# A change to a kernel

A Trainium2 kernel in raw Bass. Each change is traced through the code before it is run; then its result is given, and at the end why.

## The inputs

From the reference program:

~~~python
D_MODEL = 2048
BATCH = 1
SEQ = 256
DEPTH = 1
CTX_LEN = 256
GRID_W = 64
HEAD_DIM = 128
ATT_W = (3 * D_MODEL) // 4
N_Q_HEADS = ATT_W // HEAD_DIM
N_KV_HEADS = 4
Q_PER_KV = N_Q_HEADS // N_KV_HEADS
KV_W = N_KV_HEADS * HEAD_DIM
FNET_W = D_MODEL // 4
N_FNET_GROUPS = 4
FNET_GROUP = FNET_W // N_FNET_GROUPS
ROPE_THETA = 10000.0
ROPE_AXIS_DIM = HEAD_DIM // 2
ROPE_NFREQ = ROPE_AXIS_DIM // 2
Q_BLOCK = 128
EPS = 1e-6
OFF_Q = 0
OFF_K = OFF_Q + ATT_W
OFF_V = OFF_K + KV_W
OFF_ZA = OFF_V + KV_W
OFF_UB = OFF_ZA + ATT_W
OFF_ZB = OFF_UB + FNET_W
OFF_GA = OFF_ZB + FNET_W
OFF_GB = OFF_GA + D_MODEL
IN_W = OFF_GB + D_MODEL
R_ZA = 0
R_UB = OFF_UB - OFF_ZA
R_ZB = OFF_ZB - OFF_ZA
R_GA = OFF_GA - OFF_ZA
R_GB = OFF_GB - OFF_ZA
SB_HEADS = 16
SB_HEAD_DIM = 128
SB_BLOCK = 128
GDN_HEADS = 16
GDN_K_DIM = 128
GDN_V_DIM = 128
GDN_CONV = 4
GDN_CHUNK = 64
D_FF = -(-8 * D_MODEL // (3 * 256)) * 256
D_SB = SB_HEADS * SB_HEAD_DIM
D_GDN_K = GDN_HEADS * GDN_K_DIM
def setup_inputs(seed=0):
    out = dict(first_inputs(seed))
    for name, value in second_inputs(seed + 1).items():
        if name != "x":
            out[name + "_2"] = value
    return out
def setup_inputs(seed=0):
    import zlib
    import numpy as np
    out = dict(_drawn_inputs(seed))
    spreads = {}
    factors = {'ctx': 3.473,
     'b_ada': 8.0,
     'norm_g': 8.0,
     'q_norm_g': 8.0,
     'k_norm_g': 8.0,
     'final_g': 5.395,
     'b_mod_2': 2.756,
     'norm1_w_2': 8.0,
     'q_norm_w_2': 26.307,
     'k_norm_w_2': 28.749,
     'o_norm_w_2': 8.0,
     'norm2_w_2': 8.0}
    for name, (base, spread) in spreads.items():
        noise = np.random.default_rng([zlib.crc32(name.encode()), seed]).standard_normal(out[name].shape)
        drawn = base * np.exp(spread * noise) if base else spread * noise
        out[name] = __import__('jax').numpy.asarray(drawn.astype(out[name].dtype))
    for name, factor in factors.items():
        out[name] = (out[name] * factor).astype(out[name].dtype)
    return out
~~~

## The kernel

This version passes the check below. Parts that the changes do not touch are left out, as marked.

~~~python
import itertools
from collections import deque
from contextlib import ExitStack
import numpy as np
import concourse.bass as bass
from concourse import mybir
ACT = mybir.ActivationFunctionType
ALU = mybir.AluOpType
AX = mybir.AxisListType
F32 = mybir.dt.float32
F32R = mybir.dt.float32r
BF16 = mybir.dt.bfloat16
I32 = mybir.dt.int32
EPS = 1e-6
QS = 128 ** -0.5
NR, NH, NL = 7, 5, 4
HEADS = 5
S_PLACE = [(1, 1), (2, 2)] + [(j, p) for j in range(3, 9) for p in (2, 5)]
KV_FIRST = 7
S_LATE = 2
V_LATE, Z_LATE = 1, 1
R_Q, R_GATE, R_OUT, R_MIX, R_PROJ, R_FF = 1.08, 1.08, 1.0, 0.3, 1.0, 1.0
CALLS = 4
MARGIN = 1.2
FIRST_MARGIN = 0.3
AHEAD = 3
LOADS = 8
GROUPS = [(0, 1), (1, 1)] + [(k, 2) for k in range(2, 16, 2)]
# ... lines 29 to 31 left out
N_COLS = C_E32 + 32
M_SX, M_AX, M_SC, M_AC, M_GATE, M_MOD, M_A1, M_A2, M_ON, M_FG = 0, 1, 2, 3, 4, 5, 11, 12, 13, 14
K_ID, K_ONE, K_CT, K_ST, K_DFT, K_CS = 0, 128, 256, 512, 768, 1792
# ... lines 35 to 38 left out
    def __init__(self, handle):
        self.handle, self.value = handle, 0
    def add(self, n, when):
        self.value += n
        return [(self, self.value, when)]
def expected(tokens):
    return max((t[2] for t in tokens), default=0.0)
class Queue:
    def __init__(self, done, tail):
        self.ops, self.done, self.seen, self.time, self.tail = [], done, {}, 0.0, tail
    def wait(self, tokens):
        self.time = max(self.time, expected(tokens))
        for count, value, _ in tokens:
            if self.seen.get(count, 0) < value:
                self.seen[count] = value
                self.ops.append((count, value))
    def put(self, fn, needs, tell=True, cost=0.1):
        self.wait(needs)
        self.time += cost
        if not tell:
            self.ops.append(fn)
            return None
        count = self.done
        self.ops.append(lambda e: fn(e).then_inc(count.handle, 1))
        return count.add(1, self.time + self.tail)
    def mark(self):
        return [(self.done, self.done.value, self.time)]
    def play(self, e):
        for op in self.ops:
            if isinstance(op, tuple):
                e.wait_ge(op[0].handle, op[1])
            else:
                op(e)
class Store:
    def __init__(self, items, reserve=0):
        self.free = deque((x, []) for x in items)
        self.reserve = reserve
        self.leaving, self.left = [], []
    def take(self):
        while len(self.free) <= self.reserve:
            yield None
        return self.free.popleft()
    def give(self, item, tokens):
        to = self.left if any(item is x for x in self.leaving) else self.free
        to.append((item, tokens))
    def retire(self, items):
        self.leaving = items
        old, self.free = self.free, deque()
        for x in old:
            self.give(*x)
def block_kernel(nc, src, out):
    es = ExitStack()
    sem = lambda name: Count(es.enter_context(nc.semaphore(name)))
    base = 16512
    place = lambda name, shape, dtype, at: nc.alloc_sbuf_tensor_at(name, shape, dtype, offset=base + at)
    at = 0
    RAW = [place(f"raw{i}", [128, 1024], F32, at + 4096 * i) for i in range(NR)]
    at += 4096 * NR
    HI = [place(f"whi{i}", [128, 1024], F32R, at + 4096 * i) for i in range(NH)]
    at += 4096 * NH
    LO = [place(f"wlo{i}", [128, 1024], F32R, at + 4096 * i) for i in range(NL)]
    at += 4096 * NL
    a_h = at
    HL = place("act", [128, 2, 2, 16, 256], F32R, at)
    H, L = HL[:, 0, :, :, :], HL[:, 1, :, :, :]
    at += 65536
    a_c = at
    XC = place("xc", [128, 16, 512], F32, a_c)
    KT = place("k_t", [128, 4, 512], F32, a_c)
    V = place("v_tok", [128, 4, 512], F32, a_c + 8192)
    PB = [place(f"prob{i}", [128, 2, 512], F32, a_c + 16384 + 4096 * i) for i in range(2)]
    PTB = [place(f"prob_t{i}", [128, 4, 256], F32, a_c + 24576 + 4096 * i) for i in range(2)]
    MHL = place("m_act", [128, 2, 16, 256], F32R, a_c)
    MH, ML = MHL[:, 0, :, :], MHL[:, 1, :, :]
    XS = place("xs", [128, 16, 256], F32, a_h + 16384)
    TX2 = [place(f"tx2_{i}", [128, 512], F32, a_c + 2048 * i) for i in range(4)]
    TX = [place(f"tx{i}", [128, 256], F32, a_c + 8192 + 1024 * i) for i in range(8)]
    MA = place("merge_a", [128, 16, 256], F32, a_c)
    OB = place("out_b", [128, 16, 256], F32, a_c + 16384)
    HR = place("h_res", [128, 16, 256], F32, a_c + 16384)
    FHL = place("ff_act", [128, 2, 6, 256], F32R, a_c)
    FH, FL = FHL[:, 0, :, :], FHL[:, 1, :, :]
    at += 32768
    ACC = place("acc", [128, 2048], F32, at)
    CW = place("c_wide", [128, 16, 32], F32, at)
# ... lines 124 to 127 left out
    KB = place("kb", [128, 256], BF16, a_k + 1024 + 4 * (N_K2 - 256))
    at += 8192
    COLS = place("cols", [128, N_COLS], F32, at)
    at += 4 * N_COLS
    MOD = place("mod", [128, 16, 16], F32, at)
    at += 1024
    ONER = place("one_r", [128, 128], F32R, at + 384)
    CA = place("c_act", [128, 2, 16], F32, at + 256)
    TRIR = place("tri_r", [128, 128], F32R, at + 384 + 512)
    at += 384 + 1024
    BETA = place("beta", [128, 2, 16], F32, at)
    G = place("g", [128, 2, 16], F32, at + 128)
    GB = place("g_bias", [128, 3, 16], F32, at + 256)
    EA = place("ea", [128, 16], F32, at + 448)
    DTB = place("dtb", [128, 16], F32, at + 512)
    at += 576
    SM = [place(f"small{i}", [128, 8], F32, at + 32 * i) for i in range(32)]
    at += 1024
    SH = place("shift", [128, 16, 2], F32R, at)
# ... lines 147 to 150 left out
    def rounded(tile):
        return next(r for t, r in zip(T2 + TX2, T2R) if t is tile)
# ... lines 153 to 155 left out
    PS = [es.enter_context(nc.psum_tensor(f"ps{i}", [128, 512], F32)) for i in range(8)]
    spill = src["spill"]
    scratch = src["scratch"]
    PE, AC, DV, GP, SP = (Queue(sem(n), tail) for n, tail in
# ... lines 160 to 172 left out
    def k2(i, n=128):
        return K2[:, i - 256:i - 256 + n]
    def size(x):
        n = 1
        for d in x.shape[1:]:
            n *= d
        return n
    psum = lambda x: isinstance(x.tensor, bass.PSumTensorHandle)
    column = lambda x: x is not None and not isinstance(x, float)
    table = ["tanh"]
    def ln_table():
        if table[0] != "ln":
            table[0] = "ln"
            AC.put(lambda e: e.preload_act_table_set("natural_log_exp_and_others"), [], tell=False, cost=1.28)
    def act(o, i, func, needs, scale=1.0, bias=None, accum=None):
        kw = {"scale": scale}
        load = 0.0
        if func == ACT.Ln:
            ln_table()
        elif func == ACT.Tanh and table[0] != "tanh":
            table[0], load = "tanh", 1.29
        if bias is not None:
# ... lines 195 to 199 left out
    def copy(o, i, needs, scale=1.0):
        return act(o, i, ACT.Copy, needs, scale=scale)
    def copy_v(o, i, needs):
        return DV.put(lambda e: e.tensor_copy(o, i), needs, cost=0.07 + size(o) * (0.00104 if psum(i) else 0.00052))
    def tt(o, a, b, op, needs, q=None):
        return (q or DV).put(lambda e: e.tensor_tensor(o, a, b, op), needs, cost=max(0.4, size(o) * 0.0036) if q else 0.07 + size(o) * 0.00104)
    def ts(o, a, s1, op0, needs, s2=None, op1=None, q=None):
        cost = 0.4 if q else (0.07 + 0.06 * column(s1) + size(o) * (0.00104 if psum(a) else 0.00052))
        if op1 is None:
            return (q or DV).put(lambda e: e.tensor_scalar(o, a, s1, None, op0), needs, cost=cost)
        return (q or DV).put(lambda e: e.tensor_scalar(o, a, s1, s2, op0, op1), needs, cost=cost)
    def stt(o, a, s, b, op0, op1, needs, accum=None):
        kw = {} if accum is None else {"accum_out": accum}
        return DV.put(lambda e: e.scalar_tensor_tensor(o, a, s, b, op0, op1, **kw), needs,
                      cost=0.07 + size(o) * 0.00104 + 0.06 * column(s))
    def mm(o, w, x, start, stop, needs=(), tell=False, cost=None):
        cost = cost or 2 * max(0.107, size(o) / 1200) if x.dtype == F32 else cost or size(o) / 2265 + 0.005
        return PE.put(lambda e: e.matmul(o, w, x, start=start, stop=stop), needs, tell, cost)
    def flip(o, i, needs=(), tell=False):
        return PE.put(lambda e: e.transpose(o, i, ident), needs, tell, 0.109)
    def flip_blocks(o, i, needs):
        return DV.put(lambda e: e.transpose(o, i), needs, cost=0.1 + size(o) * 0.00104)
    def dma(o, i, count, needs=(), q=None):
        q = q or SP
        q.wait(needs)
        q.ops.append(lambda e: e.dma_start(o, i).then_inc(count.handle, 16))
        q.time += max(0.65, size(o) * 4 * 128 / 350e3)
        return count.add(16, q.time + 2.0)
    def lo_part(o, full, hi, needs):
        return tt(o, full, hi.bitcast(F32), ALU.subtract, needs)
    spare = [FIRST_MARGIN]
    def hop(tokens):
        if expected(tokens) > PE.time + 0.05:
            yield [(c, v, when - spare[0]) for c, v, when in tokens]
    def split(kt, s, full, needs, scale=1.0):
        h, l = s[0](kt), s[1](kt)
        yield from hop(needs)
        t = copy(h, full, needs, scale)
        yield from hop(t)
        if scale == 1.0:
            u = lo_part(l, full, h, needs + t)
        else:
            u = stt(l, full, scale, h.bitcast(F32), ALU.mult, ALU.subtract, needs + t)
        return t + u
    def mm_hi(u, w, rhs, first, needs):
        x, xh, xl = rhs
        if u.width == 512:
            mm(u.out, w, xl, first, False, needs)
            mm(u.out, w, xh, False, False)
        else:
            mm(both(u.bank[:, :]), w, x, first, False, needs)
    def mm_lo(u, w, rhs, last, needs, tell):
        o = u.out if u.width == 512 else u.bank[:, 256:512]
        return mm(o, w, rhs[1], False, last, needs, tell=tell)
    def join(bank, tok):
        x, f = yield from t1.take()
        yield from hop(tok + f)
        c = copy(x[:, :], bank[:, 0:256], tok + f)
        yield from hop(c)
        a = tt(x[:, :], x[:, :], bank[:, 256:512], ALU.add, c)
        banks.give(bank, a)
        return x, a
    pair = lambda j: (lambda kt: H[:, j, kt, :], lambda kt: L[:, j, kt, :])
    U, W = pair(0), pair(1)
    def rsqrt_cols(y, v, t, needs):
        k = ts(y.bitcast(I32), v.bitcast(I32), -0.5, ALU.mult, needs, float(0x5F3759DF), ALU.add, q=GP)
        for _ in range(3):
            k = tt(t, y, y, ALU.mult, k, q=GP)
            k = tt(t, t, v, ALU.mult, k, q=GP)
            k = ts(t, t, -0.5, ALU.mult, k, 1.5, ALU.add, q=GP)
            k = tt(y, y, t, ALU.mult, k, q=GP)
        return k
    def rsqrt_apart(y, v, w, needs):
        yield from hop(needs)
        r = yield from rsqrt_from(y, v, w, act(y, v, ACT.Ln, needs))
        return r
    def rsqrt_from(y, v, w, k):
        k = act(y, y, ACT.Exp, k, scale=-0.5)
        j = act(w, y, ACT.Square, k)
        yield j
        j = stt(w, v, -0.5, w, ALU.mult, ALU.mult, j)
        return stt(y, w, 1.5, y, ALU.add, ALU.mult, j + k)
    jobs = []
    def step():
        moved = False
        for j in list(jobs):
            if j[1] <= PE.time:
                try:
                    toks = next(j[0])
                    j[1] = expected(toks) + spare[0] if toks else PE.time
                    moved = moved or bool(toks)
                except StopIteration:
                    jobs.remove(j)
                    moved = True
        return moved
    def rest():
        if not step():
            later = [j[1] for j in jobs if j[1] > PE.time]
            if later:
                PE.time = min(later)
    def start(gen, n=0):
        for _ in range(n):
            next(gen)
        jobs.append([gen, 0.0])
    def result(gen):
        try:
            next(gen)
        except StopIteration as e:
            return e.value
    def settle():
        n = 0
        while jobs:
            rest()
            n += 1
            assert n < 9000, "jobs do not end"
    def grab_bank():
        n = 0
        while not banks.free:
            rest()
            n += 1
            assert n < 900, "no bank"
        return banks.free.popleft()
    banks.reserve = 1
    stream = []
    ring = {"hi": 0, "raw": 0}
    class Unit:
        def __init__(self, width, rhs, after, gate=None):
            self.width, self.rhs, self.after, self.gate = width, rhs, after, gate
            self.bank = None
        @property
        def out(self):
            return self.bank[:, :].rearrange("p (s t) -> p s t", s=2)
    def add(item):
        stream.append(item)
    def gemm(name, weights, pieces, rhs, after, width=256, kt0=0, gate=None):
        u = Unit(width, rhs, after, gate)
        k = 0
        n = sum(pieces)
        for p in pieces:
            add({"kind": "G", "src": weights(k, p), "cols": 128 * p, "unit": u,
                 "kts": list(range(k, k + p)), "last": n - 1, "kt0": kt0})
            k += p
        return u
    pe_free = {}
    raw_free = {}
    def issue(i):
        it = stream[i]
        if it["kind"] in "GSBM":
            r = ring["raw"]
            ring["raw"] += 1
            it["raw"] = r
            s = r % NR
            needs = raw_free[r - NR] if r >= NR else []
            dst = RAW[s][:, 0:it["cols"]]
            if "shape" in it:
                dst = dst.rearrange("p (a b) -> p a b", a=it["shape"])
            it["in"] = dma(dst, it["src"], raw_in[s], needs)
        elif it["kind"] == "L":
            it["run"]()
    def prepare(i):
        it = stream[i]
        kind = it["kind"]
        if kind in "GB":
            n = ring["hi"]
            ring["hi"] += 1
            it["n"] = n
            c = it["cols"]
            raw = RAW[it["raw"] % NR][:, 0:c]
            hi, lo = HI[n % NH][:, 0:c], LO[n % NL][:, 0:c]
            t = copy(hi, raw, it["in"] + (pe_free["hi", n - NH] if n >= NH else []))
            u = lo_part(lo, raw, hi, it["in"] + t + (pe_free["lo", n - NL] if n >= NL else []))
            it["hi"], it["lo"] = t, u
            raw_free[it["raw"]] = t + u
        elif kind == "M":
            kt, half = it["kt"], it["half"]
            raw = RAW[it["raw"] % NR][:, 0:1024]
            a = ACC[:, 1024 * half:1024 * half + 1024]
            w = CA[:, it["vec"], kt:kt + 1]
            key = ("acc", half)
            if kt == 0:
                t = ts(a, raw, w, ALU.mult, it["in"] + state.get(key, []) + state["c_act"])
            else:
                t = stt(a, raw, w, a, ALU.mult, ALU.add, it["in"] + state[key])
            state[key] = t
            raw_free[it["raw"]] = t
    state = {"start": True}
    def piece(it):
        kind = it["kind"]
        if kind == "G":
            run_gemm(it)
        elif kind == "X":
            it["run"]()
        elif kind in "SBF":
            it["pe"](it)
        if kind in "GSBF":
            step()
    def ready(rhs, kt):
        n = 0
        while True:
            x = rhs(kt)
            if x[1] is not None:
                return x
            rest()
            n += 1
            assert n < 2000, "operand is never queued"
    def run_gemm(it):
        u = it["unit"]
        n = it["n"]
        hi, lo = HI[n % NH], LO[n % NL]
        if u.bank is None:
            n_ = 0
            while u.gate and not u.gate():
                rest()
                n_ += 1
                assert n_ < 2000, "gate stays shut"
            u.bank, free = grab_bank()
            PE.wait(free)
        PE.wait(it["hi"])
        count = 0
        for j, kt in enumerate(it["kts"]):
            x, needs = ready(u.rhs, it["kt0"] + kt)
            mm_hi(u, hi[:, 128 * j:128 * j + 128], x, kt == 0, needs)
            count += 2
            if count >= CALLS:
                step()
                count = 0
        last = None
        for j, kt in enumerate(it["kts"]):
            x, needs = u.rhs(it["kt0"] + kt)
            w = lo[:, 128 * j:128 * j + 128]
            end = j == len(it["kts"]) - 1
            last = mm_lo(u, w, x, kt == it["last"], it["lo"], end)
            count += 1
            if count >= CALLS and not end:
                step()
                count = 0
        pe_free[("hi", n)] = pe_free[("lo", n)] = last
        if it["kts"][-1] == it["last"]:
            u.after(u.bank, last)
    def together(units, weights, **more):
        units = [Unit(*u) for u in units]
        out = []
        for k in range(0, 16, 4):
            out.append([{"kind": "B", "src": weights(i, 2, slice(128 * k, 128 * k + 512)), "shape": 2, "cols": 1024,
                         "pe": run_group, "units": units[i:i + 2], "kts": range(k, k + 4), **more}
                        for i in range(0, len(units), 2)])
        return out
    def run_group(it):
        n = it["n"]
        hi, lo = HI[n % NH], LO[n % NL]
        last = None
        at = 0
        for u in it["units"]:
            if it["kts"][0] == 0:
                u.bank, free = grab_bank()
                PE.wait(free)
            for kt in it["kts"]:
                x, needs = ready(u.rhs, kt)
                w = slice(at, at + 128)
                mm_hi(u, hi[:, w], x, kt == 0, needs + it["hi"])
                if "late" in it:
                    mm_shift(it["late"], it["units"].index(u), kt, hi[:, w], lo[:, w], it["lo"])
                last = mm_lo(u, lo[:, w], x, kt == 15, it["lo"], kt == it["kts"][-1])
                at += 128
                if kt != it["kts"][-1]:
                    step()
            if kt == 15:
                u.after(u.bank, last)
            step()
        pe_free[("hi", n)] = pe_free[("lo", n)] = last
        if "late" in it:
            for kt in it["kts"]:
                state["used", it["late"], kt] = last
            if kt == 15:
                start(shift_sums(it["late"], last))
    def mm_shift(name, i, kt, hi, lo, needs):
        if kt == 0 and i == 0:
            while ("shift", name) not in state:
                rest()
            state["sums", name], free = grab_bank()
            PE.wait(free + state["shift", name])
        o = state["sums", name][:, 2 * i:2 * i + 2]
        mm(o, hi, SH[:, kt, :], kt == 0 and i == 0, False, cost=0.06)
        mm(o, lo, SH[:, kt, :], False, kt == 15 and i == 1, needs, cost=0.06)
    def shift_sums(name, tok):
        sm, f = yield from small.take()
        yield from hop(tok + f)
        bank = state["sums", name]
        k = copy_v(sm[:, 0:4], bank[:, 0:4], tok + f)
        banks.give(bank, k)
        state["offset", name] = sm, tt(sm[:, 4:6], sm[:, 0:4:2], sm[:, 1:4:2], ALU.add, k)
    def join_late(name, i, bank, tok):
        x, a = yield from join(bank, tok)
        while ("root", name) not in state or ("offset", name) not in state:
            yield None
        r, k = state["root", name]
        sm, t = state["offset", name]
        yield from hop(a + k)
        a = tt(x[:, :], x[:, :], r, ALU.mult, a + k)
        yield from hop(a + t)
        a = act(x[:, :], x[:, :], ACT.Identity, a + t, bias=sm[:, 4 + i:5 + i])
        state["fixed", name] = state.get(("fixed", name), []) + [a]
        if len(state["fixed", name]) == 2:
            small.give(sm, a)
        return x, a
    def scaled(name, pair, n, x, slot, needs, free):
        while ("scale", name) not in state:
            yield None
        needs = needs + state["scale", name] + free
        a = MOD[:, slot, n:n + 1]
        yield from hop(needs)
        h = copy(pair[0](n), x, needs, scale=a)
        yield from hop(h)
        l = stt(pair[1](n), x, a, pair[0](n).bitcast(F32), ALU.mult, ALU.subtract, h)
        operand["raw " + name, n] = h + l
    def hasty(i, k):
        return state["start"] and k > max(i, 0) + 1 and stream[k]["kind"] == "B"
    def early(it):
        if it["kind"] == "B":
            return expected(it["in"]) <= PE.time and (ring["hi"] < NL or ("lo", ring["hi"] - NL) in pe_free)
        return it["kind"] == "S"
    def flow():
        n = len(stream)
        at = after = 0
        for i in range(-LOADS, n):
            while at <= min(i + LOADS, n - 1):
                if stream[at]["kind"] in "GSBM" and ring["raw"] >= NR and ring["raw"] - NR not in raw_free:
                    break
                issue(at)
                at += 1
            first = i >= 0 and stream[i]["kind"] == "X"
            if first:
                piece(stream[i])
            while after < n and (after <= i + AHEAD and not hasty(i, after) or after < at and early(stream[after])):
                prepare(after)
                after += 1
            if i >= 0 and not first:
                piece(stream[i])
        stream.clear()
    l_cols, l_k1, l_k2, l_misc, l_spill = (sem(n) for n in ("l_cols", "l_k1", "l_k2", "l_misc", "l_spill"))
    l_xc = [sem(f"l_xc{i}") for i in range(4)]
    def first_loads():
        state["cols"] = dma(COLS[:, :], src["cols"], l_cols)
    def act_c():
        cols = state["cols"]
        big, _ = t1.free.popleft()
        toks = []
        zero = GP.put(lambda e: e.memset(CW[:, :, :], 0.0), [], cost=0.6)
        for i, c in enumerate((C_C, C_CC, C_C2)):
            t = act(big[:, 16 * i:16 * i + 16], col(c, 16), ACT.Tanh, cols, scale=0.5)
            t = stt(big[:, 64 + 16 * i:80 + 16 * i], big[:, 16 * i:16 * i + 16], 1.0, col(c, 16), ALU.add, ALU.mult, t)
            f = big[:, 128 + 16 * i:144 + 16 * i]
            t = ts(f, big[:, 64 + 16 * i:80 + 16 * i], 0.5, ALU.mult, t)
            if i < 2:
                toks += copy(CW[:, :, i], f, t + zero)
            if i != 1:
                j = 0 if i == 0 else 1
                toks += copy(CA[:, j, :], f, t)
        state["c_act"] = toks
        t = tt(MOD[:, M_FG, :], col(C_FG, 16), col(C_FG, 16), ALU.mult, cols)
        ts(MOD[:, M_FG, :], MOD[:, M_FG, :], EPS, ALU.add, t)
        t1.give(big, toks)
    def s_pe(it):
        sec, j, kts = it["sec"], it["j"], it["kts"]
        c = 128 * GROUPS[j][1]
        if kts[0] == 0 and sec == 0:
            state["s_bank"], free = grab_bank()
            PE.wait(free + state["c_act"])
        bank = state["s_bank"]
        w = RAW[it["raw"] % NR]
        PE.wait(it["in"])
        for k, kt in enumerate(kts):
            q = kt % 4
            last = mm(bank[32 * q:32 * q + 32, c * sec:c * sec + c], CW[:, kt, :], w[:, c * k:c * k + c], kt < 4, kt >= 12,
                      tell=kt == kts[-1], cost=c / 2330)
        raw_free[it["raw"]] = state["acc", 0] = last
        if kts[-1] == 15 and sec == 1:
            start(s_cols(j, bank, last))
    def s_cols(j, bank, tok):
        k, n = GROUPS[j]
# ... lines 580 to 584 left out
        for sec in range(2):
            for b in range(n):
                x = n * sec + b
                last = mm(bank[:, 2 * x:2 * x + 2], rows[:, 128 * x:128 * x + 128], col(C_SEL, 2), True, True,
                          tell=sec == 1 and b == n - 1)
        t2.give(rows, last)
        yield from hop(last)
        toks = []
        for sec in range(2):
            for s in range(2):
                bias = col(C_BADA + 16 * (1 - sec) + k, n)
                i = bank[:, 2 * n * sec:2 * n * sec + 2 * n].rearrange("p (b s) -> p s b", s=2)[:, s, :]
                o = MOD[:, (M_AX, M_SX)[sec] + 2 * s, k:k + n]
                t = tt(o, i, bias, ALU.add, last)
                toks += t
                if sec == 0:
# ... lines 601 to 605 left out
        bank, f = yield from banks.take()
        PE.wait(f + state["k1"])
        for kt in range(16):
# ... lines 609 to 619 left out
        bank, t = state["squares"]
# ... lines 621 to 624 left out
        bank, f = yield from banks.take()
# ... lines 626 to 638 left out
    def tiles_of(j):
        return range(GROUPS[j][0], sum(GROUPS[j]))
    def scale_x(j):
        y, r = state["r_in"]
        for kt in tiles_of(j):
            state["xr", kt] = tt(XC[:, kt, :], XC[:, kt, :], y[:, :], ALU.mult, r)
        if j == len(GROUPS) - 1:
            t2.give(y, state["xr", 15])
    operand = {}
    def h_group(j):
# ... lines 649 to 653 left out
        for kt in (*tiles_of(j), None):
            made = []
            for s in range(2 if kt is not None else 0):
# ... lines 657 to 662 left out
                else:
                    t = act(u[:, :], x, ACT.Identity, f, scale=a, bias=b)
                made.append((kt, s, u, h, t))
            toks = []
            for kt_, s, u, h, t in late:
# ... lines 668 to 673 left out
            yield None
        if j < len(GROUPS) - 1:
            scale_x(j + 1)
        else:
            state["xc_read"] = toks
    def halves(x):
        return x, x[:, 0, :], x[:, 1, :]
    def rhs_u(kt):
        return halves(HL[:, :, 0, kt, :]), operand.get(("u", kt))
    def rhs_both(kt):
        return (None, H[:, :, kt, :], L[:, :, kt, :]), operand.get(("u", kt))
    kv_tok = {}
    def swap_halves(o, i, count, needs):
        dma(o[0:64, :], i[64:128, :], count, needs)
        return dma(o[64:128, :], i[0:64, :], count)
    def k_job(kv, bank, tok):
        sq, f = yield from t2.take()
# ... lines 691 to 700 left out
        bank, f = yield from banks.take()
# ... lines 702 to 731 left out
        bank, f = yield from banks.take()
# ... lines 733 to 740 left out
    def silu_job(key, bank, tok, late=None):
        x, a = yield from (join_late(*late, bank, tok) if late else join(bank, tok))
        w, f = yield from t1.take()
        yield from hop(a)
        a = act(w[:, :], x[:, :], ACT.Tanh, a + f, scale=0.5)
        yield from hop(a)
        a = stt(x[:, :], w[:, :], 1.0, x[:, :], ALU.add, ALU.mult, a)
        t1.give(w, a)
        gate_tile[key] = x, a
    def q_job(h, bank, tok):
# ... lines 751 to 760 left out
        bank, f = yield from banks.take()
# ... lines 762 to 801 left out
        for x in range(2):
            bank, f = yield from banks.take()
            PE.wait(f)
            for y_ in range(2):
                for i in range(2):
                    kt = 2 * x + y_
                    t = flip(bank[:, 256 * y_ + 128 * i:256 * y_ + 128 * i + 128], p[:, i, 128 * kt:128 * kt + 128], n,
                             tell=(y_ == 1 and i == 1))
            o = pt[:, 2 * x:2 * x + 2, :].rearrange("p a b -> p (a b)")
            yield from hop(t)
# ... lines 812 to 818 left out
        yield ev
        while ("za", h) not in gate_tile or ("v", kv) not in kv_tok:
            yield None
        bank, f = yield from banks.take()
        for kt in range(4):
# ... lines 824 to 833 left out
    def fourier_job(g, bank, tok):
        u, c = yield from join(bank, tok)
        yield c
        bank, f = yield from banks.take()
# ... lines 838 to 847 left out
        bank, f = yield from banks.take()
        PE.wait(f + c)
        for i in range(2):
            for x in range(2):
                t = mm(bank[:, 0:256], a[:, 256 * i + 128 * x:256 * i + 128 * x + 128],
                       K1[:, K_DFT + 512 * i + 256 * x:K_DFT + 512 * i + 256 * x + 256],
                       i == 0 and x == 0, i == 1 and x == 1, tell=i == 1 and x == 1)
        t2.give(a, t)
        z, zt = gate_tile.pop(("zb", g))
# ... lines 857 to 863 left out
    def tanh_job(key, bank, tok):
        w, a = yield from join(bank, tok)
        yield from hop(a)
        gate_tile[key] = w, act(w[:, :], w[:, :], ACT.Tanh, a, scale=0.5)
    def gated_job(key, bank, tok, done):
        x, t = yield from join(bank, tok)
        while key not in gate_tile:
            yield None
        w, a = gate_tile.pop(key)
        yield from hop(t + a)
        a = stt(x[:, :], w[:, :], 1.0, x[:, :], ALU.add, ALU.mult, t + a)
        t1.give(w, a)
        yield from done(x, a)
    def merge1_a(n):
        def done(w, a):
            gate_tile["ya", n] = w, a
            yield a
        return done
    M_pair = (lambda kt: MH[:, kt, :], lambda kt: ML[:, kt, :])
    def merge1_b(n):
        def done(w, a):
            x, b = gate_tile.pop(("ya", n))
            t = tt(w[:, 0:256], w[:, 0:256], x[:, 0:256], ALU.add, a + b)
            t1.give(x, t)
            operand["m", n] = yield from split(n, M_pair, w[:, 0:256], t + state["attn_done"], 0.5)
            t1.give(w, operand["m", n])
        return done
    def rhs_m(kt):
        return halves(MHL[:, :, kt, :]), operand.get(("m", kt))
    def rhs_p(kt):
        return halves(HL[:, :, 1, kt, :]), operand.get(("w", kt))
    def add_scaled(o, bank, g, x, needs):
        t = stt(o, bank[:, 256:512], g, x, ALU.mult, ALU.add, needs)
        return stt(o, bank[:, 0:256], g, o, ALU.mult, ALU.add, t)
# ... lines 898 to 924 left out
        bank, f = yield from banks.take()
# ... lines 926 to 950 left out
    def operands(pair, name, x, a, b, r, needs):
        made = {}
        for n in range(18):
# ... lines 954 to 963 left out
            if n > 1:
# ... lines 965 to 969 left out
                yield None
    def x2_job(y, r1, last):
        toks = last
        for n in range(16):
            x = XS[:, n, :]
            toks = stt(x, x, col(C_FG + n), y[:, 0:256], ALU.mult, ALU.mult, r1 + last)
            if n % 2:
                yield None
        while len(state.get(("fixed", "u"), [])) < 2:
            yield None
        t2.give(y, toks + sum(state["fixed", "u"], []))
        state["spilled"] = dma(spill, XS[:, :, :], l_spill, toks)
    def m_sum(it):
        key = ("acc", it["half"])
        a = ACC[:, 1024 * it["half"]:1024 * it["half"] + 1024].rearrange("p (j q i) -> p j q i", q=4, i=32)
        bank, f = grab_bank()
        PE.wait(f + state[key])
        for q in range(4):
            o = bank[32 * q:32 * q + 32, 0:256].rearrange("p (j i) -> p j i", i=32)
            t = mm(o, ones[:, 0:32], a[:, :, q, :], True, True, tell=q == 3, cost=0.11)
        state[key] = t
        start(m_keep(it["slot"], 8 * it["half"], it["bias"], bank, t))
# ... lines 992 to 1006 left out
    def section(slot, needs):
        if slot == M_MOD + 1:
            a1 = MOD[:, M_A1, :]
            j = stt(a1, MOD[:, slot, :], 1.0, col(C_N1, 16), ALU.add, ALU.mult, needs)
            state["scale", "u"] = tt(a1, a1, col(C_FG, 16), ALU.mult, j)
        elif slot == M_MOD + 4:
            state["scale", "u2"] = stt(MOD[:, M_A2, :], MOD[:, slot, :], 1.0, col(C_N2, 16), ALU.add, ALU.mult, needs)
        elif slot in (M_MOD, M_MOD + 3):
            h = copy(SH[:, :, 0], MOD[:, slot, :], needs + state.get(("used", "u", 15), []))
            l = lo_part(SH[:, :, 1], MOD[:, slot, :], SH[:, :, 0], h)
            state["shift", "u" if slot == M_MOD else "u2"] = h + l
    def m_items():
        secs = [(M_GATE, 0, C_BADA + 32, lambda kt, h: src["w_ada"][128 * kt:128 * kt + 128, 1024 * h:1024 + 1024 * h])]
        for s in (1, 0, 2, 4, 3, 5):
            secs.append((M_MOD + s, 1, C_BMOD + 16 * s,
                         lambda kt, h, s=s: src["w_mod"][128 * kt:128 * kt + 128, 2048 * s + 1024 * h:2048 * s + 1024 * h + 1024]))
        for slot, vec, bias, w in secs:
            for kt in range(16):
                for half in range(2):
                    yield {"kind": "M", "src": w(kt, half), "cols": 1024, "vec": vec, "kt": kt, "half": half}
            for half in range(2):
                yield {"kind": "F", "pe": m_sum, "slot": slot, "half": half, "bias": bias}
    m_next = m_items()
    m_credit = [0.0]
    def ms(rate):
        m_credit[0] += rate
        while m_credit[0] >= 1:
            m_credit[0] -= 1
            it = next(m_next, None)
            if it:
                add(it)
    w1 = src["w1"]
    tile1 = lambda n: lambda k, p: w1[n, :, 128 * k:128 * k + 128 * p]
    def load_first():
        state["k1"] = dma(K1[:, 0:256], src["k1"][:, 0:256], l_k1)
        state["xc"] = [dma(XC[:, 4 * i:4 * i + 4, :], src["xc"][:, 4 * i:4 * i + 4, :], l_xc[i]) for i in range(4)]
        state["one_r"] = copy(ONER[:, :], ones, state["k1"])
    def load_k1():
        state["k1"] = dma(K1[:, 256:], src["k1"][:, 256:], l_k1)
# ... lines 1046 to 1051 left out
    def s_group(j):
        return [{"kind": "S", "src": src["w_s"][i], "cols": 1024, "pe": s_pe, "sec": sec, "j": j, "kts": range(kt, kt + m)}
                for i, (j_, sec, kt, m) in enumerate(_s_tiles()) if j_ == j]
    units = [Unit(512, rhs_both, lambda b, t, i=i: start((k_job if i < 4 else v_job)(i % 4, b, t))) for i in range(KV_FIRST)]
    k_group_pieces = deque({"kind": "B", "src": src["w_kv"][i, :, 0:128 * m * n], "cols": 128 * m * n, "pe": run_group,
                            "units": units[u:u + m], "kts": range(k, k + n)} for i, (u, m, k, n) in enumerate(_kv_tiles()))
    landed = deque()
    def run_landed():
        landed.popleft()()
    def load_piece():
        it = k_group_pieces.popleft()
        landed.append(lambda: run_group(it))
        add({**it, "pe": lambda new: it.update(new)})
    s_tiles = [(x, (j, i) in S_PLACE) for j in range(len(GROUPS)) for i, x in enumerate(s_group(j))]
    for n, (x, loads) in enumerate(s_tiles):
        add(x)
        if loads:
            load_piece()
        if n >= S_LATE and s_tiles[n - S_LATE][1]:
            add({"kind": "X", "run": run_landed})
    while k_group_pieces:
# ... lines 1073 to 1076 left out
    HALVES = (8, 8)
    def end_start():
        spare[0] = MARGIN
        state["start"] = False
    add({"kind": "X", "run": end_start})
    for i in range(KV_FIRST, 8):
        gemm(f"v{i}", tile1(12 + i), HALVES, rhs_both, lambda b, t, i=i: start(v_job(i - 4, b, t)), width=512)
        ms(2 * R_Q)
    for h in range(12):
# ... lines 1086 to 1096 left out
    def gates1(n):
        gemm(f"ga{n}", tile1(40 + n), HALVES, rhs_u, lambda b, t, n=n: start(tanh_job(("ga", n), b, t)))
        ms(R_GATE)
        gemm(f"gb{n}", tile1(56 + n), HALVES, rhs_u, lambda b, t, n=n: start(tanh_job(("gb", n), b, t)))
        ms(R_GATE)
    def projs1(n):
        gemm(f"pa{n}", tile_p(n), (6, 6), rhs_p, lambda b, t, n=n: start(gated_job(("ga", n), b, t, merge1_a(n))))
        ms(R_GATE)
        gemm(f"pb{n}", tile_pb(n), (4,), rhs_p, lambda b, t, n=n: start(gated_job(("gb", n), b, t, merge1_b(n))), kt0=12)
# ... lines 1106 to 1111 left out
    def reload_x():
        settle()
        v = src["xc"].rearrange("p k (s t) -> p k s t", s=2)
        needs = state["p_last"]
        state["xs_in"] = dma(XS[:, :, :], v[:, :, 0, :], l_misc, needs)
    def last_proj():
        state["p_last"] = PE.mark()
        reload_x()
        for n in range(16):
            del operand["u", n]
# ... lines 1122 to 1128 left out
    def load_k2():
        needs = state["fourier_done"] + state["attn_done"]
        t = dma(K2[:, :], src["k2"], l_k2, needs)
        dma(EA[:, :], src["a_log"].to_broadcast([128, 16]), l_k2)
        t = dma(DTB[:, :], src["dt_bias"].to_broadcast([128, 16]), l_k2)
        a = copy(KB[:, 0:128], ident, t)
        b = copy(KB[:, 128:256], k2(K_SBM), t)
        b = copy(TRIR[:, :], k2(K_TRI), t)
        c = act(EA[:, :], EA[:, :], ACT.Exp, t)
        state["k2"] = t + b + c
    def more_tiles():
        free = PE.mark()
        for x in TX:
            t1.give(x, free)
        for x in TX2:
            t2.give(x, free)
# ... lines 1145 to 1183 left out
    def sb_v(h, bank, tok):
        vt, c = yield from join(bank, tok)
        yield c
        b2, f = yield from banks.take()
        PE.wait(f + c)
        flip(b2[:, 0:128], vt[:, 0:128])
        t = flip(b2[:, 128:256], vt[:, 128:256], tell=True)
        yield from hop(t)
        c = copy(vt[:, :], b2[:, 0:256], t)
        banks.give(b2, c)
        gate_tile["vt", h] = vt, c
    def sb_main(h):
        keys = [(n, h) for n in ("qn", "kg", "rk", "vt")]
        while any(k not in gate_tile for k in keys):
# ... lines 1198 to 1200 left out
        bank, f = yield from banks.take()
# ... lines 1202 to 1232 left out
        bank, f = yield from banks.take()
# ... lines 1234 to 1246 left out
        bank, f = yield from banks.take()
# ... lines 1248 to 1256 left out
    def ba_pe(it):
        n = it["n"]
        hi, lo = HI[n % NH], LO[n % NL]
        bank, f = grab_bank()
        PE.wait(f + it["hi"] + it["lo"])
        o = bank[0:32, 0:256]
        for kt in range(16):
            x, needs = ready(rhs_u, kt)
            w = slice(32 * kt, 32 * kt + 32)
            mm(o, hi[:, w], x[2], kt == 0, False, needs)
            mm(o, hi[:, w], x[1], False, False)
            last = mm(o, lo[:, w], x[1], False, kt == 15, tell=kt == 15)
        pe_free["hi", n] = pe_free["lo", n] = last
        start(ba_job(bank, last))
    def ba_job(bank, tok):
        r, f = yield from t1.take()
# ... lines 1273 to 1275 left out
        bank, f = yield from banks.take()
# ... lines 1277 to 1298 left out
        bank, f = yield from banks.take()
# ... lines 1300 to 1314 left out
    def conv_job(h, x, bank, tok):
# ... lines 1316 to 1347 left out
        else:
            k = stt(y[:, :], th[:, :], 1.0, y[:, :], ALU.add, ALU.mult, a)
            t1.give(th, k)
            gate_tile["v", h] = y, k
    def both(x):
        return x.rearrange("p (a t) -> p a t", a=2)
    def two(x):
        return x.unsqueeze(1).to_broadcast([128, 2, x.shape[1]])
    def picked(x, s, first=0):
        return bass.AP(tensor=x[:, :].tensor, offset=128 * first, ap=[[256, 128], [2 * s, 64 // s], [128 * (1 - 2 * first) + s, 2], [1, s]])
    def inverse(h, l, c):
# ... lines 1359 to 1395 left out
        bank, f = yield from banks.take()
# ... lines 1397 to 1458 left out
        bank, f = yield from banks.take()
# ... lines 1460 to 1472 left out
        bank, f = yield from banks.take()
# ... lines 1474 to 1482 left out
        bank, f = yield from banks.take()
# ... lines 1484 to 1488 left out
        bank, f = yield from banks.take()
# ... lines 1490 to 1494 left out
        bank, f = yield from banks.take()
# ... lines 1496 to 1503 left out
        bank, f = yield from banks.take()
# ... lines 1505 to 1530 left out
        bank, f = yield from banks.take()
# ... lines 1532 to 1540 left out
    def ob_job():
        for h in range(16):
            while ("ob", h) not in state:
                yield None
            operand["ob", h] = yield from split(h, W, OB[:, h, :], state["ob", h] + state["pa_done"])
            yield operand["ob", h]
# ... lines 1547 to 1574 left out
    def rhs_oa(kt):
        return halves(HL[:, :, 1, kt, :]), operand.get(("oa", kt))
    def rhs_ob(kt):
        return halves(HL[:, :, 1, kt, :]), operand.get(("ob", kt))
    def rhs_m2(kt):
        return halves(HL[:, :, 0, kt, :]), operand.get(("m2", kt))
    def rhs_u2(kt):
        return halves(HL[:, :, 1, kt, :]), operand.get(("u2", kt))
    def rhs_raw(kt):
        return halves(HL[:, :, 0, kt, :]), operand.get(("raw u", kt))
    def rhs_raw2(kt):
        return halves(HL[:, :, 1, kt, :]), operand.get(("raw u2", kt))
    def reload_h():
        n = 0
        while ("ob", 15) not in operand:
            rest()
            n += 1
            assert n < 2000, "operand is never made"
        needs = [t for h in range(16) for t in operand["ob", h]]
        state["h_in"] = dma(HR[:, :, :], spill, l_spill, needs + state["spilled"])
# ... lines 1595 to 1621 left out
        bank, f = yield from banks.take()
# ... lines 1623 to 1642 left out
    def up_job(half, i, bank, tok):
        x, t = yield from join(bank, tok)
        while ("wg", half, i) not in gate_tile:
            yield None
        w, a = gate_tile.pop(("wg", half, i))
        yield from hop(t + a)
        a = tt(w[:, :], w[:, :], x[:, :], ALU.mult, t + a)
        t1.give(x, a)
        operand["ff", half, i] = yield from split(i, (ff_hi, ff_lo), w[:, :], a + state.get("down", []), 0.5)
        t1.give(w, operand["ff", half, i])
# ... lines 1653 to 1673 left out
    def enter2():
        load_k2()
        more_tiles()
        state["on"] = ts(MOD[:, M_ON, 0:1], col(C_ON), 0.5, ALU.mult, [])
    def gate_a(n):
        gemm(f"ga{n}", tile2(112 + n), HALVES, rhs_u, lambda b, t, n=n: start(tanh_job(("ga2", n), b, t)))
        ms(R_PROJ)
    def proj_a(n):
        def after(b, t, n=n):
            start(pa_job(n, b, t))
            if n == 15:
                state["pa_done"] = t
                start(ob_job())
        gemm(f"pa{n}", tile_o("p_a")(n), HALVES, rhs_oa, after)
        ms(R_PROJ)
    def stick(h, x):
        def after(b, t, h=h, x=x):
            start((sb_q, sb_k, sb_v)[x](h, b, t))
            if x == 2:
                start(sb_main(h))
        if h < 2 and x < 2:
            return 256, rhs_u if h else rhs_raw, after
        if h < 16:
            gemm(f"{'qkv'[x]}a{h}", tile2(16 * x + h), HALVES, rhs_u, after)
            ms(R_MIX)
    def delta(h, x):
        if not 0 <= h < 16:
            return
        if x == 3:
            gemm(f"zb{h}", tile2(96 + h), HALVES, rhs_u, lambda b, t, h=h: start(silu_job(("z", h), b, t)))
            ms(R_MIX)
            return
        def after(b, t, h=h, x=x):
            start(conv_job(h, x, b, t))
            if x == 0:
                start(gdn_main(h))
# ... lines 1710 to 1714 left out
    first = together([stick(0, 0), stick(0, 1)], lambda i, m, w: w2[0:17:16, :, w].rearrange("u p c -> p u c"), late="u")
# ... lines 1716 to 1733 left out
    def retire_tiles():
        t1.retire(TX)
        t2.retire(TX2)
    add({"kind": "X", "run": retire_tiles})
    LEAD = 5
# ... lines 1739 to 1744 left out
    def gate_b(n):
        def after(b, t, n=n):
            start(tanh_job(("gb2", n), b, t))
            if n == 15:
                state["u_done"] = t
        gemm(f"gb{n}", tile2(128 + n), HALVES, rhs_u, after)
        ms(R_PROJ)
    def proj_b(n):
        gemm(f"pb{n}", tile_o("p_b")(n), HALVES, rhs_ob, lambda b, t, n=n: start(pb_job(n, b, t)))
        ms(R_PROJ)
    LEAD = 6
# ... lines 1756 to 1763 left out
    def last_b():
        state["b_last"] = PE.mark()
    add({"kind": "X", "run": last_b})
    add({"kind": "X", "run": ln_table})
    first = together([(256, rhs_m2, lambda b, t, n=n: start(out2_job(n, b, t))) for n in range(2)],
                     lambda i, m, w: src["w_out2"][0:2, :, w].rearrange("u p c -> p u c"))
# ... lines 1770 to 1778 left out
    def feed(half, i, x):
        early = half == 0 and i < (2 if x else 4)
        late = ("u2", i) if early and i < 2 and not x else None
        def after(b, t):
            start(up_job(half, i, b, t) if x else silu_job(("wg", half, i), b, t, late))
        if early:
            return 256, rhs_raw2 if late else rhs_u2, after
        gemm(f"w{'gu'[x]}{half}_{i}", tile_o(("w_gate", "w_up")[x])(22 * half + i), HALVES, rhs_u2, after)
        ms(R_FF)
    first = together([feed(0, 0, 0), feed(0, 1, 0)], lambda i, m, w: src["w_gate"][0:2, :, w].rearrange("u p c -> p u c"), late="u2")
# ... lines 1789 to 1806 left out
        def _(e):
            PE.play(e)
        @block.scalar
        def _(e):
            AC.play(e)
        @block.vector
        def _(e):
            DV.play(e)
        @block.gpsimd
        def _(e):
            GP.play(e)
        @block.sync
        def _(e):
            SP.play(e)
    es.close()
def _s_tiles():
    return [(j, sec, kt, 8 // n) for j, (k, n) in enumerate(GROUPS) for sec in range(2) for kt in range(0, 16, 8 // n)]
def _kv_tiles():
    return [(u, m, k, n) for k, n in GROUPS for u, m in ([(0, 7)] if n == 1 else [(0, 3), (3, 4)])]
def _constants():
# ... lines 1827 to 1831 left out
    pos = np.stack([np.repeat(np.arange(4.0), 64), np.tile(np.arange(64.0), 4)])
# ... lines 1833 to 1854 left out
def _lay_out(x):
# ... lines 1856 to 1885 left out
    def put(at, a):
        cols[:, at:at + a.shape[1]] = a
    for at, n in ((C_C, "c"), (C_CC, "c_ctx"), (C_C2, "c_2"), (C_BADA, "b_ada"), (C_NG, "norm_g"), (C_FG, "final_g"),
                  (C_BMOD, "b_mod_2"), (C_N1, "norm1_w_2"), (C_N2, "norm2_w_2"), (C_QN, "q_norm_w_2"), (C_KN, "k_norm_w_2"),
                  (C_ON, "o_norm_w_2")):
# ... lines 1891 to 1896 left out
    cols[:, C_E32:C_E32 + 32] = np.tile(np.eye(32), (4, 1))
# ... lines 1898 to 1901 left out
def kernel(**inputs):
# ... lines 1903 to 1907 left out
    src = {k: nc.dram_tensor("in_" + k, v.shape, F32, kind="ExternalInput").ap() for k, v in arrays.items()}
    src["spill"] = nc.dram_tensor("spill", (128, 16, 256), F32).ap()
    src["scratch"] = nc.dram_tensor("scratch", (16, 256), F32).ap()
    out = nc.dram_tensor("out_0_dram", (2048, 256), F32, kind="ExternalOutput").ap()
# ... lines 1912 to 1915 left out
~~~

## The check

Each version is built for the chip and then run in the instruction-level simulator with its race detector on. The run must end, and the outputs must be finite and agree with the reference within bounds. A version can fail by a data race, a semaphore race, a deadlock, NaN or inf, wrong values, a read of memory that it has not written, or a refusal by the build. The simulator fills memory that was never written with NaN and refuses most reads of bytes that still belong to an earlier tile.

## Change 1, to the kernel above

~~~diff
--- before.py
+++ after.py
@@ -241,13 +241,12 @@
         else:
             u = stt(l, full, scale, h.bitcast(F32), ALU.mult, ALU.subtract, needs + t)
         return t + u
-    def mm_hi(u, w, rhs, first, needs):
+    def mm_hi(u, w, rhs, first, needs, tell=False):
         x, xh, xl = rhs
         if u.width == 512:
             mm(u.out, w, xl, first, False, needs)
-            mm(u.out, w, xh, False, False)
-        else:
-            mm(both(u.bank[:, :]), w, x, first, False, needs)
+            return mm(u.out, w, xh, False, False, tell=tell)
+        return mm(both(u.bank[:, :]), w, x, first, False, needs, tell=tell)
     def mm_lo(u, w, rhs, last, needs, tell):
         o = u.out if u.width == 512 else u.bank[:, 256:512]
         return mm(o, w, rhs[1], False, last, needs, tell=tell)
@@ -325,7 +324,7 @@
     class Unit:
         def __init__(self, width, rhs, after, gate=None):
             self.width, self.rhs, self.after, self.gate = width, rhs, after, gate
-            self.bank = None
+            self.bank, self.low = None, []
         @property
         def out(self):
             return self.bank[:, :].rearrange("p (s t) -> p s t", s=2)
@@ -418,12 +417,24 @@
         count = 0
         for j, kt in enumerate(it["kts"]):
             x, needs = ready(u.rhs, it["kt0"] + kt)
-            mm_hi(u, hi[:, 128 * j:128 * j + 128], x, kt == 0, needs)
+            end = j == len(it["kts"]) - 1
+            t = mm_hi(u, hi[:, 128 * j:128 * j + 128], x, kt == 0, needs, end)
             count += 2
             if count >= CALLS:
                 step()
                 count = 0
-        last = None
+        pe_free["hi", n] = t + it["lo"]
+        u.low.append(it)
+        if it["kts"][-1] == it["last"] or u.width == 512 or len(u.low) == 2:
+            for x in u.low:
+                last = run_low(u, x)
+            u.low = []
+        if it["kts"][-1] == it["last"]:
+            u.after(u.bank, last)
+    def run_low(u, it):
+        n = it["n"]
+        lo = LO[n % NL]
+        count = 0
         for j, kt in enumerate(it["kts"]):
             x, needs = u.rhs(it["kt0"] + kt)
             w = lo[:, 128 * j:128 * j + 128]
@@ -433,9 +444,8 @@
             if count >= CALLS and not end:
                 step()
                 count = 0
-        pe_free[("hi", n)] = pe_free[("lo", n)] = last
-        if it["kts"][-1] == it["last"]:
-            u.after(u.bank, last)
+        pe_free["lo", n] = last
+        return last
     def together(units, weights, **more):
         units = [Unit(*u) for u in units]
         out = []
@@ -514,6 +524,8 @@
         operand["raw " + name, n] = h + l
     def hasty(i, k):
         return state["start"] and k > max(i, 0) + 1 and stream[k]["kind"] == "B"
+    def has_room(k):
+        return stream[k]["kind"] not in "GB" or ring["hi"] < NL or ("lo", ring["hi"] - NL) in pe_free
     def early(it):
         if it["kind"] == "B":
             return expected(it["in"]) <= PE.time and (ring["hi"] < NL or ("lo", ring["hi"] - NL) in pe_free)
@@ -530,7 +542,7 @@
             first = i >= 0 and stream[i]["kind"] == "X"
             if first:
                 piece(stream[i])
-            while after < n and (after <= i + AHEAD and not hasty(i, after) or after < at and early(stream[after])):
+            while after < n and (after <= i + AHEAD and not hasty(i, after) and has_room(after) or after < at and early(stream[after])):
                 prepare(after)
                 after += 1
             if i >= 0 and not first:
~~~

### Trace

1. The diff, hunk by hunk.
 - `mm_hi` gains `tell` and returns the token of its last matmul.
 - `Unit` gains `low`, a list of pieces whose low matmuls are outstanding.
 - `run_gemm` sets `pe_free["hi", n] = t + it["lo"]` after the high loop, appends the piece to `u.low`, and drains the list on the last piece, at width 512, or at length 2.
 - `run_low` does the low matmuls from `LO[n % NL]` and sets `pe_free["lo", n]`.
 - `has_room(k)` is new, and `flow` applies it to look-ahead prepares. No buffer, bank or semaphore is added.

2. Token shapes. `end` is true for the piece's last kt, so the final `mm_hi` calls `PE.put` with `tell=True`, and `count.add` returns a list. `it["lo"]` is the list from `lo_part`, so the sum is legal. `run_group` ignores the return and passes no `tell`. `both` is defined later in the same function but is called only when `flow` runs, as before.

3. Is HI released too early? Two engines read a HI slot: PE in the high matmuls and DV in `lo_part(lo, raw, hi, ...)`. Formerly the last low matmul had waited on `it["lo"]`, so its token covered both. piece 25 copies into HI slot 0 with needs `it["in"] + pe_free["hi", 20]`, which holds the PE token of piece 20's last high matmul and the DV token. The Trainium skill's PSUM page says MATMULs start and complete in program order, so that PE token covers all earlier high matmuls of the piece. At width 512 the told matmul is the `xh` one, the second of the pair, so it covers `xl` too. `run_low` never reads HI. Both readers are waited for.

4. Is LO overwritten while low matmuls are deferred? Take a unit with HALVES (8,8), pieces n=20 and n=21.
 - Piece 20: high kts 0..7, `u.low` length 1, not last, width 256, so no low work. `("lo",20)` is absent; its data is in LO[0].
 - Piece 21: high kts 8..15, then low 20 (LO[0]) and low 21 (LO[1]).
 - The next writer of LO[0] is piece 24, whose `lo_part` needs `pe_free["lo", 20]`, the told final low matmul of piece 20. The order holds.

5. Does the lookup raise KeyError? In iteration i at piece 20, AHEAD=3 could reach n=23, which needs `("lo",19)`, already drained by the prior unit. At piece 21's iteration, n=24 would need `("lo",20)`, which is absent before that piece runs. If the look-ahead reaches it, `has_room` compares `ring["hi"] - NL` = 20 and stops the prepare. The number tested is the one `prepare(after)` will take, since `ring["hi"]` grows only there. The HI lookup needs `("hi", n-5)`. Piece n-5 ran before n-4, and n-4 is drained when there is room, so the key exists. At n=4 there is no HI lookup. The `early` arm carries the same test for B and admits S, which looks up neither key.

6. Can the stop leave piece i unprepared? A blocked item has n_k = p+4, with p the deferred piece. Piece p+1 is the same unit's next piece, because `gemm` adds its pieces consecutively. So when p+1 runs, its own test asks for lo p-3. The earlier units drained completely, so that key is present. The blocked index lies beyond the pieces p+1, p+2 and p+3. Hence `after > i` whenever `piece(stream[i])` runs. Three pieces, say (8,8,6), drain as two then one. Pieces (4,) drain at once. Two outstanding at the drain is the most.

7. Head-of-line effect on M and F items. A blocked G also delays M items behind it, while `F` reads `state[key]` from M items before its own index. All items at or below i are prepared by step 6, so F still sees the complete sum. Looking ahead less only moves an ACC rewrite later relative to an F.

8. Could the loads fall behind, so that a prepare lacks `it["in"]`? `issue` breaks when `ring["raw"] - NR` is unprepared, so seven raw items beyond `after` can be in flight, or else `at` reaches i+9. At worst, catching up takes four items, i through i+3. Four is under seven, and the `needs = raw_free[r - NR]` lookup is guarded by the break. No gap.

9. The PSUM group. The high matmul of kt 0 has start True over `both(u.bank[:, :])`, all 512 columns of one bank. Every later high matmul has start False. Low matmuls write `u.bank[:, 256:512]` with start False and accumulate on set bits. The order is now high 0..15, low 0..7, low 8..15. Stop is true only for `kt == it["last"]`, kt 15, which is in the second `run_low`. Each product is still added exactly once, with `w = lo[:, 128*j:...]` indexed by the piece's own j. For `kt0=12`, kts 0..3 map to rhs 12..15 in both loops. Jobs run by `step()` in between take other banks from the pool. Only rounding order changes.

10. Are rhs operands overwritten before the deferred low reads? The low matmuls of kts 0..7 now follow the second piece's high ones, and `rest()` in `ready` may queue other jobs meanwhile. Printed release tokens for `gemm` operands are the unit's final token (`state["pa_done"] = t`, `state["u_done"] = t`) or `PE.mark()` from X items, which sit outside a unit. `u.after(u.bank, last)` runs after the drain, with `last` from the final piece. The `del operand["u", n]` lines are in an X item too. No printed writer keys on a half unit. The writers of `state["down"]` are in left-out lines and are not guessed at.

11. Could the queues wait on each other? Each wait names a token already returned by an earlier `put` or `dma`, so generation order is a topological order. Deferred lows are emitted later, but no token refers to them before that. At width 512 and in `run_group` the draining order is as before. Shifted job timing could reach an assert such as "no bank", yet the gemm holds one bank per unit exactly as before.

12. Weighing. The riskiest new access is the LO slot read by a deferred low matmul while DV prepares four pieces on. It closes with `pe_free["lo", n] = last` as the need and `has_room` holding back the lookup. The early HI release closes with `t + it["lo"]`. What remains is schedule sensitivity in unseen jobs. The forecast is a pass.

Verdict before the run: it passes the check (chance of passing: 88 in 100).

### Result

The version passed the check. It also gave the right result on a Trainium2 chip.

## Why change 1 passed

A near version failed with a data race:

~~~text
RaceCondition: Single-core race (core 0)
WRITE(whi3_59) without proper synchronization with prior op READ(whi3_59) which is DVE instruction #3104, but this WRITE is only synchronized with DVE instructions through #3103.
Prior Instruction I-29607 : DVE TensorTensor wait:S[pe]>=2093 out=[dt.float32r@wlo3_64_set:[[1024, 128], [1, 896]]] in=[dt.float32@raw4_53_set:[[1024, 128], [1, 896]], dt.float32@whi3_59_set:[[1024, 128], [1, 896]]] op=AluOpType.subtract  update:S[dve]++1
[cut]
~~~

From that version to this one:

~~~diff
--- before.py
+++ after.py
@@ -424,5 +424,5 @@
                 step()
                 count = 0
-        pe_free["hi", n] = t
+        pe_free["hi", n] = t + it["lo"]
         u.low.append(it)
         if it["kts"][-1] == it["last"] or u.width == 512 or len(u.low) == 2:
~~~

The easiest break was a HI slot's reuse. Two engines read the slot: PE in the high matmuls, and DV in `u = lo_part(lo, raw, hi, it["in"] + t + ...)`. The next writer is `copy(hi, raw, ...)` on AC five pieces later, which needs `pe_free["hi", n - NH]`.

Before the change that token came from the last low matmul. It had waited on `it["lo"]`, so it covered the subtract as well. The changed code takes `t` from the last high matmul, which waits only on `it["hi"]` and the operand. `pe_free["hi", n] = t + it["lo"]` adds the subtract back.

The near version had `t` alone. Its message shows this pair: a WRITE of `whi3_59` against DVE #3104, a `subtract` reading `whi3_59` and writing `wlo3_64`, with the write synchronized only through #3103. The writer is not named; the only write to a HI slot in the printed code is that AC copy. The deciding rule, that every reader must be covered before reuse, follows from the code and the message.

LO slots are kept by `pe_free["lo", n] = last`, set after the deferred matmuls. `has_room` stops `prepare` from looking that key up before it exists. All products still accumulate into the unit's one bank, with start True only at kt 0.

The trace in hindsight. The forecast was right, and step 3 decided it: it named both readers of HI and the token that covers each, which is the exact fault of the near version.

Step 8 is false in "`issue` breaks when `ring["raw"] - NR` is unprepared": for kind S, `raw_free` is set in `s_pe`, when the piece runs, not in `prepare`. The margin survives, since seven raw items from i on still reach past i+3.

Step 10 says the `del` lines "are in an X item too"; the line that adds `last_proj` is not printed, so this is a guess. Its operand lifetimes also rest on left-out writers. The passing run settles that doubt and step 11's "no bank" assert for this schedule.

To carry over. When a buffer's release moves from a late instruction to an earlier one, list every engine that reads the buffer and check that the new token still covers each reader the late one had waited for.
